# A change to a kernel

A Trainium2 kernel in Tile for eight cores. Each change is traced through the code before it is run; then its result is given, and at the end why.

## The inputs

From the reference program:

~~~python
D_MODEL = 2048
BATCH = 1
SEQ = 128
DEPTH = 1
DEC_BATCH = 1
DEC_SEQ = 512
PAST_LEN = 256
GRID_W = 64
N_HEADS = 16
N_KV_HEADS = 4
HEAD_DIM = 128
Q_GROUP = N_HEADS // N_KV_HEADS
ATTN_WIDTH = N_HEADS * HEAD_DIM
KV_WIDTH = N_KV_HEADS * HEAD_DIM
WINDOW = 128
BLOCK = 128
CONV_WIDTH = D_MODEL // 2
CONV_KERNEL = 31
N_EXPERTS = 16
D_EXPERT = D_MODEL // 2
EC_FACTOR = 2
ROPE_BASE = 10000.0
EPS = 1e-6
N_MOD = 6
NEG = -1e30
SPLITS = (2 * CONV_WIDTH,
          2 * CONV_WIDTH + ATTN_WIDTH,
          2 * CONV_WIDTH + ATTN_WIDTH + KV_WIDTH,
          2 * CONV_WIDTH + ATTN_WIDTH + 2 * KV_WIDTH,
          2 * CONV_WIDTH + ATTN_WIDTH + 2 * KV_WIDTH + D_MODEL)
IN_COLS = 2 * CONV_WIDTH + ATTN_WIDTH + 2 * KV_WIDTH + 2 * D_MODEL
kernel_name = "hybrid_diffusion_conformer_swa_ec_step"
_drawn_inputs = setup_float32
def setup_float32(seed: int = 0) -> dict:
    key = jax.random.key(0)
    ks = jax.random.split(key, 32)
    f32 = jnp.float32
    nrm = lambda k, shp, s: jax.random.normal(k, shp, f32) * s
    D = D_MODEL
    return {
        "x_prompt": nrm(ks[0], (BATCH, SEQ, D), 1.0),
        "x_sample": nrm(ks[1], (DEC_BATCH, DEC_SEQ, D), 1.0),
        "c": nrm(ks[2], (DEC_BATCH, D), 1.0),
        "cache_k": nrm(ks[3], (DEC_BATCH, DEPTH, PAST_LEN, N_KV_HEADS, HEAD_DIM), 1.0),
        "cache_v": nrm(ks[4], (DEC_BATCH, DEPTH, PAST_LEN, N_KV_HEADS, HEAD_DIM), 1.0),
        "c_ctx": nrm(ks[5], (D,), 1.0),
        "w_ada": nrm(ks[6], (DEPTH, D, N_MOD * D), 0.5 * D ** -0.5),
        "b_ada": nrm(ks[7], (DEPTH, N_MOD * D), 0.01),
        "norm1_g": 1.0 + nrm(ks[8], (DEPTH, D), 0.01),
        "w_in": nrm(ks[9], (DEPTH, D, IN_COLS), D ** -0.5),
        "conv_dw": nrm(ks[10], (DEPTH, CONV_KERNEL, CONV_WIDTH), CONV_KERNEL ** -0.5),
        "conv_dw_b": nrm(ks[11], (DEPTH, CONV_WIDTH), 0.01),
        "conv_ln_g": 1.0 + nrm(ks[12], (DEPTH, CONV_WIDTH), 0.01),
        "conv_ln_b": nrm(ks[13], (DEPTH, CONV_WIDTH), 0.01),
        "w_conv_out": nrm(ks[14], (DEPTH, CONV_WIDTH, D), CONV_WIDTH ** -0.5),
        "attn_sink": nrm(ks[15], (DEPTH, N_HEADS), 0.5),
        "w_attn_out": nrm(ks[16], (DEPTH, ATTN_WIDTH, D), ATTN_WIDTH ** -0.5),
        "w_out": nrm(ks[17], (DEPTH, D, D), D ** -0.5),
        "norm2_g": 1.0 + nrm(ks[18], (DEPTH, D), 0.01),
        "w_router": nrm(ks[19], (DEPTH, D, N_EXPERTS), D ** -0.5),
        "b_router": nrm(ks[20], (DEPTH, N_EXPERTS), 0.01),
        "w_exp_gate": nrm(ks[21], (DEPTH, N_EXPERTS, D, D_EXPERT), D ** -0.5),
        "w_exp_up": nrm(ks[22], (DEPTH, N_EXPERTS, D, D_EXPERT), D ** -0.5),
        "w_exp_down": nrm(ks[23], (DEPTH, N_EXPERTS, D_EXPERT, D), D_EXPERT ** -0.5),
        "final_norm_g": 1.0 + nrm(ks[24], (D,), 0.01),
    }
def setup_float32(seed=0):
    import zlib
    import numpy as np
    out = dict(_drawn_inputs(seed))
    spreads = {}
    factors = {'cache_k': 6.151,
     'cache_v': 5.115,
     'b_ada': 4.327,
     'norm1_g': 5.971,
     'conv_dw_b': 8.0,
     'conv_ln_g': 8.0,
     'conv_ln_b': 8.0,
     'attn_sink': 8.0,
     'norm2_g': 8.0,
     'b_router': 8.0,
     'final_norm_g': 5.661}
    for name, (base, spread) in spreads.items():
        noise = np.random.default_rng([zlib.crc32(name.encode()), seed]).standard_normal(out[name].shape)
        drawn = base * np.exp(spread * noise) if base else spread * noise
        out[name] = __import__('jax').numpy.asarray(drawn.astype(out[name].dtype))
    for name, factor in factors.items():
        out[name] = (out[name] * factor).astype(out[name].dtype)
    return out
def setup_inputs():
    return {k: jnp.asarray(v).astype(jnp.bfloat16) for k, v in setup_float32(0).items()}
~~~

## The kernel

This version passes the check below. Parts that the changes do not touch are left out, as marked.

~~~python
import numpy as np
import ml_dtypes
from concourse import mybir
import concourse.bass as bass
BF = mybir.dt.bfloat16
FH = mybir.dt.float16
F32 = mybir.dt.float32
FR = mybir.dt.float32r
A = mybir.AluOpType
AF = mybir.ActivationFunctionType
AX = mybir.AxisListType
ALL = ("core_a", "core_b", "hbm")
GROUPS = [list(range(8))]
D = 2048
EPS = 1e-6
SCALE = 128 ** -0.5
def input_shard_spec():
    return {
        "cache_k": (None, None, None, ("core_a", "core_b"), None),
        "cache_v": (None, None, None, ("core_a", "core_b"), None),
        "norm1_g": (None, ALL),
        "conv_dw": (None, None, ALL),
# ... lines 23 to 36 left out
def _consts():
# ... lines 38 to 43 left out
    for o in range(128):
        if o % 64 < 32:
            rot[o + 32, o] = -1.0
        else:
            rot[o - 32, o] = 1.0
    ident = np.eye(128)
# ... lines 50 to 58 left out
    cf = np.concatenate([ident, np.tile(np.arange(64.0), (128, 1)), sel], axis=1).astype(np.float32)
    cs = np.concatenate([np.cos(ang), np.sin(ang)], axis=1).astype(np.float32)
    return cb, cf, cs
def kernel(tc, ins, outs):
# ... lines 63 to 68 left out
    V, S, G, PE = nc.vector, nc.scalar, nc.gpsimd, nc.tensor
    with tc.sbuf_pool(name="sb", bufs=1) as sb, tc.sbuf_pool(name="mp", bufs=1) as mp, \
            tc.psum_pool(name="pb", bufs=3) as pbig, tc.psum_pool(name="psm", bufs=2) as psml:
        OA, OB, OC, OZ, OG, O1, O2, OR = 0, 20, 40, 52, 62, 77.5, 98, 138
        cur = {}
        def mt(name, shape, dt, off):
            return mp.tile(shape, dt, name=name, offset=int(off * 1024))
        def seq(region, base):
            cur[region] = base
        def mn(region, name, shape, dt):
            n = int(np.prod(shape[1:])) * (2 if dt in (BF, FH) else 4)
            n = (n + 31) // 32 * 32
            t = mp.tile(shape, dt, name=name, offset=int(cur[region] * 1024))
            cur[region] += n / 1024
            return t
        def big(name):
            return pbig.tile([128, 2, 512], F32, name=name, tag="big")
        def flat(t):
            return t[:].rearrange("p a b -> p (a b)")
        def small(name, dt=F32):
            return psml.tile([128, 512 if dt == F32 else 1024], dt, name=name, tag="sm")
        def ag(dst, src, pattern="R p f -> S p R f", **kw):
            return ag2([(dst, src, dict(repeat=pattern))])[0]
        def ag2(items):
            with tc.collective(replica_groups=GROUPS, shared_outs=[d for d, _, _ in items], sems=len(items)) as cc:
                trig = []
                for (d, s_, kw), sem in zip(items, cc.sems):
                    inc = cc.remote_dma_broadcast_einops(d, s_, remote_sem=sem, **kw)
                    trig.append(cc.last_trigger)
                    cc.wait_inc(sem, inc, acquire=[d])
            return trig
        def block(outs_):
            cm = tc.collective(replica_groups=GROUPS, shared_outs=outs_, sems=len(outs_))
            return cm, cm.__enter__()
        def bc(cc, i, dst, src, **kw):
            kw = kw or dict(repeat="R p f -> S p R f")
            inc = cc.remote_dma_broadcast_einops(dst, src, remote_sem=cc.sems[i], **kw)
            t = cc.last_trigger
            cc.wait_inc(cc.sems[i], inc, acquire=[dst])
            return t
        def sync_dep(i, on):
            tc.add_manual_dep(i.ins, on.ins.name,
                              mybir.DependencyInfo(mybir.DependencyClass.Sync, mybir.DependencyReason.DATA), reason="order")
        wq = []
        fence = [None]
        def wload(out, in_, window=3):
            i = nc.sync.dma_start(out=out, in_=in_)
            if len(wq) >= window:
                sync_dep(i, wq[-window])
            if fence[0] is not None:
                sync_dep(i, fence[0])
            wq.append(i)
        def wload2(v, src):
            h = v.shape[1] // 2
            wload(v[:, 0:h], src[:, 0:h])
            wload(v[:, h:], src[:, h:])
        def wslot(name, off, k=16):
            return mt(name, [128, k, 4096 // k], BF, off)
        cc2 = sb.tile([128, 2, 16], BF, name="cc2")
        S.dma_start(out=cc2[:, 0, :], in_=ins["c"][0].rearrange("(p j) -> p j", j=16))
        S.dma_start(out=cc2[:, 1, :], in_=ins["c_ctx"].rearrange("(p j) -> p j", j=16))
        brow = mt("brow", [1, 2, 256], BF, OG + 10)
        brow2 = mt("brow2", [1, 4, 256], BF, O2 + 38)
        n1row = mt("n1row", [1, 256], BF, OG + 11)
        xt = mt("xt", [128, 5, D], BF, OA)
        xorder = (4, 0, 1, 2, 3)
        def xload(t):
            src = ins["x_sample"][0, t * 128:(t + 1) * 128, :] if t < 4 else ins["x_prompt"][0]
            wload(xt[:, t, :], src)
        xload(4)
        cb = sb.tile([128, cb_np.shape[1]], BF, name="cb")
        S.dma_start(out=cb[:, 0:128], in_=cb_d[:, 0:128])
        S.dma_start(out=n1row[:], in_=ins["norm1_g"][:, :])
        def ada(m, off):
            t = wslot(f"wada{m}", off)
            wload2(t, ins["w_ada"][0].rearrange("(p j) n -> p j n", j=16)[:, :, bass.ds(pid * 256 + m * D, 256)])
            return t
        wa = {1: ada(1, O2), 0: ada(0, O2 + 8)}
        for m in range(2):
            nc.sync.dma_start(out=brow[:, m, :], in_=ins["b_ada"][:, bass.ds(pid * 256 + m * D, 256)])
        xload(0)
        xload(1)
        cf = sb.tile([128, cf_np.shape[1]], F32, name="cf")
        ident, mask_a, mask_b, neg_base = cb[:, 0:128], cb[:, 128:256], cb[:, 256:384], cb[:, 384:1280]
        identf, iota, sel = cf[:, 0:128], cf[:, 128:192], cf[:, 192:448]
        identh = sb.tile([128, 128], FH, name="identh")
        V.tensor_copy(identh[:], ident)
        ones = sb.tile([128, 2], BF, name="ones")
        G.memset(ones[:], 1.0)
        bsel = sb.tile([1, 4], BF, name="bsel")
        G.memset(bsel[:], 0.0)
        G.memset(bsel[:, 0:2], 1.0)
        nhalf = sb.tile([128, 5], F32, name="nhalf")
        G.memset(nhalf[:], -0.5)
        th = sb.tile([128, 2, 16], F32, name="th")
# ... lines 164 to 166 left out
        scx = sb.tile([128, 16, 4], FH, name="scx")
        V.tensor_copy(scx[:, :, 0:2].rearrange("p j c -> p c j"), th[:])
        V.tensor_tensor(scx[:, :, 2:4].rearrange("p j c -> p c j"), th[:], scx[:, :, 0:2].rearrange("p j c -> p c j"), A.subtract)
        ss1 = sb.tile([128, 5, 2], F32, name="ss1")
        rs1 = sb.tile([128, 5], F32, name="rs1")
        dg = mt("dg", [128, 6, 128], FH, OG + 12)
        def x_stats(t):
            ja = mt("junk", [128, 1024], BF, OB + (t % 2) * 4)
            jb = mt("junk", [128, 1024], BF, OB + (t % 2) * 4 + 2)
            S.activation(ja[:], xt[:, t, 0:1024], AF.Square, accum_out=ss1[:, t, 0:1])
            V.scalar_tensor_tensor(jb[:], xt[:, t, 1024:D], 1.0, xt[:, t, 1024:D], A.mult, A.mult, accum_out=ss1[:, t, 1:2])
            V.tensor_tensor(rs1[:, t:t + 1], ss1[:, t, 0:1], ss1[:, t, 1:2], A.add)
            V.tensor_scalar(rs1[:, t:t + 1], rs1[:, t:t + 1], 1.0 / D, EPS, A.mult, A.add)
            G.tensor_tensor(rs1[:, t:t + 1], rs1[:, t:t + 1], nhalf[:, 0:1], A.pow)
            V.tensor_scalar(dg[:, t, :], ident, rs1[:, t:t + 1], None, A.mult)
            if t == 4:
                V.scalar_tensor_tensor(dg[:, 5, :], ident, rs1[:, 4:5], dg[:, 4, :], A.mult, A.subtract)
        for t in xorder[:3]:
            x_stats(t)
        def mod_cols(ps, c0, m, h):
            for j in range(16):
                PE.matmul(ps[:, c0:c0 + 4], wa[m][:, j, h * 128:(h + 1) * 128], scx[:, j, :], start=j == 0, stop=False)
            b_ = brow[:, m] if m < 2 else brow2[:, m - 2]
            PE.matmul(ps[:, c0:c0 + 4], b_[:, h * 128:(h + 1) * 128], bsel[:], start=False, stop=True)
        psm = small("psm")
# ... lines 192 to 196 left out
        mc = sb.tile([128, 18], F32, name="mc")
        V.tensor_copy(mc[:], psm[:, 0:18])
        mcv = mc[:, 0:16].rearrange("p (m h l c) -> p m h l c", m=2, h=2, l=2)
        mod_mine = sb.tile([128, 2, 2, 2], F32, name="mod_mine")
        mt1 = sb.tile([128, 2, 2], F32, name="mt1")
# ... lines 202 to 205 left out
        mod_all = sb.tile([128, 8, 8], F32, name="mod_all")
# ... lines 207 to 210 left out
        wi = ins["w_in"][0].rearrange("(k p) n -> p k n", p=128)
        kva = mt("w_kva", [128, 2, 16, 128], BF, OR)
        w_kv, w_a = kva[:, 0], kva[:, 1]
        wload(w_kv, wi[:, :, bass.ds((pid % 2) * 512 + (pid // 2) * 128 + 4096, 128)])
        w_q = wslot("w_q", OR + 8)
        wload2(w_q, wi[:, :, bass.ds(pid * 256 + 2048, 256)])
        cs = mt("cs", [128, 2, 512], F32, O2 + 34)
        wload(cs[:].rearrange("p a b -> p (a b)"), cs_d[:, :])
        nc.sync.dma_start(out=cb[:, 128:], in_=cb_d[:, 128:])
        rot = sb.tile([128, 128], FR, name="rot")
        cw = sb.tile([34, 128], BF, name="cw")
        for i_, (lo, hi, nm) in enumerate(((0, 31, "conv_dw"), (31, 32, "conv_dw_b"), (32, 33, "conv_ln_g"), (33, 34, "conv_ln_b"))):
            nc.sync.dma_start(out=cw[lo:hi, :], in_=ins[nm][0] if i_ == 0 else ins[nm][:, :])
        w_gt = mt("w_gt", [128, 16, 128], BF, OR + 16)
        wload(w_gt, wi[:, :, bass.ds(pid * 128 + 1024, 128)])
        wload(w_a, wi[:, :, bass.ds(pid * 128, 128)])
        ck = sb.tile([128, 2, 128], BF, name="ck")
        nc.sync.dma_start(out=ck[:], in_=ins["cache_k"][0, 0, :, 0, :].rearrange("(b p) d -> p b d", p=128))
        cv = sb.tile([128, 2, 128], BF, name="cv")
        nc.sync.dma_start(out=cv[:], in_=ins["cache_v"][0, 0, :, 0, :].rearrange("(b p) d -> p b d", p=128))
        sink = sb.tile([128, 2], BF, name="sink")
        nc.sync.dma_start(out=sink[:], in_=ins["attn_sink"][:, :].to_broadcast([128, 2]))
        nc.sync.dma_start(out=cf[:], in_=cf_d[:, :])
        for m in range(2, 6):
            nc.sync.dma_start(out=brow2[:, m - 2, :], in_=ins["b_ada"][:, bass.ds(pid * 256 + m * D, 256)])
        w_ga = wslot("w_ga", OR + 24)
        wload2(w_ga, wi[:, :, bass.ds(pid * 256 + 5120, 256)])
        w_gb = wslot("w_gb", OR + 32)
        wload2(w_gb, wi[:, :, bass.ds(pid * 256 + 7168, 256)])
        for t in xorder[3:]:
            x_stats(t)
        hT = mt("hT", [128, 16, 640], FH, OB)
        hlo = mt("hlo", [128, 16, 128], FH, O1 + 16)
        hp = mt("hp", [128, 16, 128], F32, OG)
        for g in range(4):
# ... lines 246 to 257 left out
        for i in range(16):
# ... lines 259 to 263 left out
            if i % 8 in (1, 4, 6):
                V.tensor_scalar(hT[:, i, 0:512], ps[:, 0, :], s1, sh1, A.mult, A.add)
            else:
                S.activation(hT[:, i, 0:512], ps[:, 0, :], AF.Identity, bias=sh1, scale=s1)
        wa[2] = ada(2, OA)
        wa[3] = ada(3, OA + 8)
        w_co = mt("w_co", [128, 8, 256], BF, OR + 20)
        wload(w_co, ins["w_conv_out"][0].rearrange("(k p) n -> p k n", p=128))
        n2b = sb.tile([128, 256], BF, name="n2b")
        nc.sync.dma_start(out=n2b[:], in_=ins["norm2_g"][:, :].to_broadcast([128, 256]))
        fgb = sb.tile([128, 256], BF, name="fgb")
        nc.sync.dma_start(out=fgb[:], in_=ins["final_norm_g"][:].unsqueeze(0).to_broadcast([128, 256]))
        brb = sb.tile([128, 16], BF, name="brb")
        nc.sync.dma_start(out=brb[:], in_=ins["b_router"][:, :].to_broadcast([128, 16]))
        wrb = sb.tile([128, 2, 16], BF, name="wrb")
        nc.sync.dma_start(out=wrb[:], in_=ins["w_router"][0].rearrange("(h p) e -> p h e", p=128))
        wr = sb.tile([128, 2, 16], FR, name="wr")
        xs = sb.tile([128, 5, 256], BF, name="xs")
        nc.sync.dma_start(out=xs[:, 0:4, :], in_=ins["x_sample"][0].rearrange("(t p) d -> p t d", p=128)[:, :, bass.ds(pid * 256, 256)])
        nc.sync.dma_start(out=xs[:, 4, :], in_=ins["x_prompt"][0][:, bass.ds(pid * 256, 256)])
        def proj(w, c, name, lo=False):
            ps = big(name)
            for k in range(16):
                wt = w[:, k, c * 128:(c + 1) * 128]
                PE.matmul(ps[:, 0, :], wt, hT[:, k, 0:512], start=k == 0, stop=k == 15)
                PE.matmul(ps[:, 1, 0:128], wt, hT[:, k, 512:640], start=k == 0, stop=k == 15 and not lo)
                if lo:
                    PE.matmul(ps[:, 1, 0:128], wt, hlo[:, k, :], start=False, stop=k == 15)
            return flat(ps)[:, 0:640]
        V.tensor_copy(rot[:], cb[:, 1280:1408])
        kv_mine = mt("kv_mine", [128, 768], FH, OG + 13.5)
        ps = proj(w_kv, 0, "ps_kv", True)
        V.tensor_copy(kv_mine[:, 0:640], ps)
        V.tensor_tensor(kv_mine[:, 640:768], ps[:, 512:640], kv_mine[:, 512:640], A.subtract)
        kv_all = mt("kv_all", [128, 8, 768], FH, OC)
        ag(kv_all[:], kv_mine[:])
        seq("2", O2)
        qr = mn("2", "qr", [128, 2, 512], FR)
        rt_off = Poff = cur["2"]
        seq("2", O2 + 9)
        qf = mn("2", "qf", [128, 2, 512], FR)
        kf_off = O2 + 9
        qp = mn("2", "qp", [128, 2, 128], F32)
        kr = mn("2", "kr", [128, 512], FR)
        kp = mn("2", "kp", [128, 128], F32)
        kvsel = mn("2", "kvsel", [128, 2, 768], FH)
        vt = mn("2", "vt", [128, 5, 128], FH)
        ckT = mn("2", "ckT", [128, 256], FR)
        assert cur["2"] <= O2 + 24
        def rope(dst, raw, name, n):
            ps = small(name)
            PE.matmul(ps[:], rot[:], raw, start=True, stop=True)
            t2 = mt("rope_t", [128, 512], F32, rt_off)
            t1 = mt("rope_u", [128, 512], F32, rt_off + 2)
            V.tensor_tensor(t2[:], ps[:], cs[:, 1], A.mult)
            V.tensor_tensor(t1[:], raw, cs[:, 0], A.mult)
            V.tensor_tensor(dst, t1[:], t2[:], A.add)
        for h in range(2):
# ... lines 322 to 324 left out
            rope(qr[:, h, :], qf[:, h, :], f"ps_rq{h}", h)
        w_ao = wslot("w_ao", OR + 8)
        wload2(w_ao, ins["w_attn_out"][0].rearrange("(k p) n -> p k n", p=128))
        sinkf = sb.tile([128, 2], F32, name="sinkf")
# ... lines 329 to 337 left out
        V.tensor_tensor(kp[:], kvsel[:, 0, 512:640], kvsel[:, 0, 640:768], A.add)
        ps = small("ps_vt", FH)
        for t in range(5):
            PE.transpose(ps[:, t * 128:(t + 1) * 128], kvsel[:, 1, t * 128:(t + 1) * 128], identh[:])
        V.tensor_copy(vt[:].rearrange("p a b -> p (a b)"), ps[:, 0:640])
        stk = mt("stk", [128, 2, 4, 128], BF, O1 + 16)
        ps = small("ps_sk", FH)
        for r in range(8):
            PE.transpose(ps[:, r * 128:(r + 1) * 128], kv_all[:, r, 512:640], identh[:])
# ... lines 347 to 349 left out
        rows = sb.tile([128, 3, 2, 256], F32, name="rows")
        mcol = sb.tile([128, 4, 2, 2], F32, name="mcol")
        def mod_second(m):
            ps = small("ps_m")
            for h in range(2):
                mod_cols(ps, h * 4, m, h)
            m8 = sb.tile([128, 8], F32, name="m8", tag="m8", bufs=2)
            V.tensor_copy(m8[:], ps[:, 0:8])
            v = m8[:].rearrange("p (h l c) -> p h l c", h=2, l=2)
            V.tensor_tensor(mcol[:, m - 2], v[:, :, 0], v[:, :, 1], A.add)
        def mod_rows(q, m):
# ... lines 361 to 369 left out
            elif q == 1:
                for c in range(2):
                    V.scalar_tensor_tensor(rows[:, 1, c, :], pv[:, c, :], 1.0, n2b[:], A.add, A.mult)
            else:
                V.tensor_copy(rows[:, 2], pv)
        def mod_second_a():
            mod_rows(0, 2)
            mod_second(3)
            wa[4] = ada(4, OA)
            wa[5] = ada(5, OA + 8)
        mod_second_a()
        ps_cw = small("ps_cw", BF)
        PE.transpose(ps_cw[:, 0:34], cw[:], ident[0:34, 0:34])
        cwc = sb.tile([128, 34], F32, name="cwc")
        V.tensor_copy(cwc[:, 31:32], ps_cw[:, 31:32])
        for lo, hi in ((0, 31), (32, 34)):
            V.tensor_scalar(cwc[:, lo:hi], ps_cw[:, lo:hi], 0.5, None, A.mult)
        seq("1", O1)
        diag = mn("1", "diag", [128, 31, 128], BF)
        for k in range(31):
            V.tensor_scalar(diag[:, k, :], ident, cwc[:, k:k + 1], None, A.mult)
        zpad = mn("1", "zpad", [128, 700], FH)
        G.memset(zpad[:], 0.0)
        tg = mn("1", "tg", [128, 640], FH)
        zc = mn("1", "zc", [128, 640], F32)
        zch = mn("1", "zch", [128, 640], FH)
        zs_off = cur["1"]
        zsq = mn("1", "zsq", [128, 640], FH)
        zn = mn("1", "zn", [128, 640], F32)
        tz = mn("1", "tz", [128, 640], F32)
        assert cur["1"] <= O2, cur
        ps_gt = proj(w_gt, 0, "ps_gt")
        S.activation(tg[:], ps_gt, AF.Tanh, scale=0.5)
        ps_a = proj(w_a, 0, "ps_a")
        V.scalar_tensor_tensor(zpad[:, 15:527], tg[:, 0:512], 1.0, ps_a[:, 0:512], A.add, A.mult)
        V.scalar_tensor_tensor(zpad[:, 557:685], tg[:, 512:640], 1.0, ps_a[:, 512:640], A.add, A.mult)
        w_o = wslot("w_o", OR)
        mod_rows(1, 4)
        mod_rows(2, 5)
# ... lines 409 to 420 left out
        st_mine = sb.tile([128, 10], F32, name="st_mine")
        V.tensor_copy(st_mine[:], ps_st[:, 0:10])
        st_all = sb.tile([128, 8, 10], F32, name="st_all")
        zs_all = mt("zs_all", [128, 8, 640], FH, OZ)
        cm0, cc0 = block([st_all[:], zs_all[:]])
        bc(cc0, 0, st_all[:], st_mine[:])
        seq("g", OG)
        tga = mn("g", "tga", [128, 2, 640], FH)
        tgb = mn("g", "tgb", [128, 2, 640], FH)
        attm = mn("g", "attm", [128, 2, 640], FH)
        comb = mn("g", "comb", [128, 2, 640], FH)
        ccv = mn("g", "ccv", [128, 2, 640], F32)
        def gate_steps():
            for w, dst, nm in ((w_ga, tga, "ga"), (w_gb, tgb, "gb")):
                for c in range(2):
                    ps = big(f"ps_{nm}{c}")
                    for k in range(16):
                        wt = w[:, k, c * 128:(c + 1) * 128]
                        PE.matmul(ps[:, 0, :], wt, hT[:, k, 0:512], start=k == 0, stop=k == 15)
                        PE.matmul(ps[:, 1, 0:128], wt, hT[:, k, 512:640], start=k == 0, stop=k == 15)
                        yield
                    S.activation(dst[:, c, :], flat(ps)[:, 0:640], AF.Tanh, scale=0.5)
        gs = gate_steps()
        def filler(n):
            for _ in range(n):
                next(gs, None)
        def blk(j):
            return ([b for b in (j - 1, j, j + 1) if 0 <= b < 4], 2) if j < 4 else ([4], 0)
        def att_scores(n_, h, j):
            blocks, nctx = blk(j)
            nl = len(blocks)
            W = (nl + nctx) * 128
            w0 = 512 - nl * 128
            P = mt("P", [128, 640], FH, Poff + 1.25 * (n_ % 2))
            mx = sb.tile([128, 4], F32, name="mx", tag="mx", bufs=2)
            den = sb.tile([128, 2], F32, name="den", tag="den", bufs=2)
            sf = flat(big("ps_s"))
            if j < 4:
# ... lines 459 to 464 left out
                PE.matmul(sf[:, 512:768], qr[:, h, j * 128:(j + 1) * 128], ckT[:], start=True, stop=True)
            else:
                PE.matmul(sf[:, w0:512], qp[:, h, :], kp[:], start=True, stop=True)
            V.reduce_max(mx[:, 0:1], sf[:, w0:w0 + W], axis=AX.X)
# ... lines 469 to 476 left out
        def att_out(n_, h, j, P, W):
            blocks, nctx = blk(j)
            nl, nck = len(blocks), W // 128
            PT = mt("PT", [128, 5, 128], FH, Poff + 2.5 + 1.25 * (n_ % 2))
            ps = small("ps_pt", FH)
            for c in range(nck):
                PE.transpose(ps[:, c * 128:(c + 1) * 128], P[:, c * 128:(c + 1) * 128], identh[:])
            (V.tensor_copy if n_ % 2 else S.copy)(PT[:, 0:nck, :].rearrange("p c q -> p (c q)"), ps[:, 0:W])
            po = small("ps_av")
            for c in range(nck):
                v_c = vt[:, blocks[c], :] if c < nl else cv[:, c - nl, :]
                PE.matmul(po[:, 0:128], v_c, PT[:, c, :], start=c == 0, stop=c == nck - 1)
            S.copy(attm[:, h, j * 128:(j + 1) * 128], po[:, 0:128])
        def conv_norm():
            stt = sb.tile([128, 10], F32, name="stt")
            V.tensor_reduce(stt[:], st_all[:].rearrange("p r f -> p f r"), AX.X, A.add)
            V.tensor_scalar(stt[:], stt[:], 1.0 / 1024, None, A.mult)
            var = sb.tile([128, 5], F32, name="var")
            V.tensor_tensor(var[:], stt[:, 0:5], stt[:, 0:5], A.mult)
            V.tensor_tensor(var[:], stt[:, 5:10], var[:], A.subtract)
            lnab = sb.tile([128, 2, 5], F32, name="lnab")
            V.tensor_scalar(var[:], var[:], 0.0, EPS, A.max, A.add)
            G.tensor_tensor(lnab[:, 0, :], var[:], nhalf[:], A.pow)
            V.scalar_tensor_tensor(lnab[:, 1, :], stt[:, 0:5], -1.0, lnab[:, 0, :], A.mult, A.mult)
            for q in range(2):
                ps = big("ps_ln")
                for t in range(5):
                    PE.transpose(flat(ps)[:, t * 128:(t + 1) * 128], lnab[:, q, t:t + 1].to_broadcast([128, 128]), identf)
                V.tensor_tensor(zn[:], (zn if q else zc)[:], flat(ps)[:, 0:640], A.add if q else A.mult)
            V.tensor_scalar(zn[:], zn[:], cwc[:, 32:33], cwc[:, 33:34], A.mult, A.add)
            S.activation(tz[:], zn[:], AF.Tanh)
            zs = mt("zs", [128, 640], FH, zs_off)
            V.scalar_tensor_tensor(zs[:], tz[:], 1.0, zn[:], A.add, A.mult)
            bc(cc0, 1, zs_all[:], zs[:])
            cm0.__exit__(None, None, None)
        att_all = [mt(f"att_all{h}", [128, 8, 640], FH, O1 + 10 * h) for h in range(2)]
        order = [(h, j) for h in range(2) for j in (0, 1, 2, 3, 4)]
        prev = None
        for n_, (h, j) in enumerate(order):
            cur_ = (n_, h, j) + att_scores(n_, h, j)
            filler(7)
            if prev is not None:
                att_out(*prev)
                if prev[0] == 4:
                    bc(cc1, 0, att_all[0][:], attm[:, 0, :])
            if n_ == 1:
                conv_norm()
                cm1, cc1 = block([att_all[0][:], att_all[1][:]])
            prev = cur_
        filler(3)
        att_out(*prev)
        bc(cc1, 1, att_all[1][:], attm[:, 1, :])
        cm1.__exit__(None, None, None)
        filler(1000)
        sh2f = mcol[:, 1].rearrange("p h c -> p (h c)")
        sh2r = sb.tile([128, 4, 128], FR, name="sh2r")
        V.tensor_copy(sh2r[:], sh2f.unsqueeze(2).to_broadcast([128, 4, 128]))
        V.tensor_copy(wr[:], wrb[:])
        slots = [O2 + 24, OC, OA, OA + 8, OR + 24, OR + 32, OR + 16, OR + 8, O1, O1 + 8, OR, 16, 24, 32,
                 O2 + 24, OC, OA, OA + 8, O2, O2 + 8, OR + 24, OR + 32, OR + 16, OR + 8]
        ns = len(slots)
        npiece = [0]
        trig = {}
        def piece(name, k, src):
            t = mt(name, [128, k, 4096 // k], BF, slots[npiece[0] % ns])
            fence[0] = trig.get("h") if npiece[0] >= 11 else trig.get("comb1") if npiece[0] >= 7 else None
            npiece[0] += 1
            wload2(t, src)
            return t
        for c in range(2):
            ps = big("ps_co")
            for k in range(8):
                PE.matmul(ps[:, 0, :], w_co[:, k, c * 128:(c + 1) * 128], zs_all[:, k, 0:512], start=k == 0, stop=k == 7)
                PE.matmul(ps[:, 1, 0:128], w_co[:, k, c * 128:(c + 1) * 128], zs_all[:, k, 512:640], start=k == 0, stop=k == 7)
            V.scalar_tensor_tensor(ccv[:, c, :], tga[:, c, :], 1.0, flat(ps)[:, 0:640], A.add, A.mult)
        comb_all = [mt(f"comb_all{c}", [128, 8, 640], FH, OB + 10 * c) for c in range(2)]
        rt_all = mt("rt_all", [128, 8, 121], F32, O2 + 32)
        h_all = mt("h_all", [128, 8, 1280], BF, O2)
        GT_all = mt("GT_all", [128, 8, 640], BF, OZ)
        cm2, cc2_ = block([comb_all[0][:], comb_all[1][:], rt_all[:], h_all[:], GT_all[:]])
        ps_ao = [big("ps_ao0"), big("ps_ao1")]
        def ao(c, par):
            ps = ps_ao[c]
            for r_ in range(8):
                wt = w_ao[:, 2 * r_ + par, c * 128:(c + 1) * 128]
                PE.matmul(ps[:, 0, :], wt, att_all[par][:, r_, 0:512], start=r_ == 0 and par == 0, stop=r_ == 7 and par == 1)
                PE.matmul(ps[:, 1, 0:128], wt, att_all[par][:, r_, 512:640], start=r_ == 0 and par == 0, stop=r_ == 7 and par == 1)
        ao(0, 0)
        ao(1, 0)
        for c in range(2):
            ao(c, 1)
            tmpc = mt("tmpc", [128, 640], F32, OA + 16)
            V.scalar_tensor_tensor(tmpc[:], tgb[:, c, :], 1.0, flat(ps_ao[c])[:, 0:640], A.add, A.mult)
            V.tensor_tensor(comb[:, c, :], tmpc[:], ccv[:, c, :], A.add)
            trig[f"comb{c}"] = bc(cc2_, c, comb_all[c][:], comb[:, c, :])
        x1 = sb.tile([128, 5, 256], F32, name="x1")
        seq("g", OG)
        h_mine = mn("g", "h_mine", [128, 5, 256], BF)
        hTm = mn("g", "hTm", [128, 2, 640], FR)
        xe = mn("g", "xe", [128, 16, 2, 80], BF)
        hid = mn("g", "hid", [128, 2, 8, 80], BF)
        rt = sb.tile([128, 121], F32, name="rt")
        ps_o = [big(f"ps_o{i}") for i in range(3)]
        def wo(t, par):
            for r_ in range(8):
                PE.matmul(ps_o[t // 2][:, t % 2, 0:256], comb_all[par][:, r_, t * 128:(t + 1) * 128], w_o[:, 2 * r_ + par, :],
                          start=r_ == 0 and par == 0, stop=r_ == 7 and par == 1)
        for t in (4, 0, 1, 2, 3):
            wo(t, 0)
        for t in (4, 0, 1, 2, 3):
            c = t // 4
            wo(t, 1)
            ps = ps_o[t // 2][:, t % 2, :]
            tmp = mt("x1t", [128, 256], F32, OC + 10 + t % 2)
            hf = mt("hf", [128, 256], F32, O1 + 16 + t % 2)
            V.tensor_tensor(tmp[:], ps[:, 0:256], rows[:, 0, c, :], A.mult)
            V.tensor_tensor(x1[:, t, :], tmp[:], xs[:, t, :], A.add)
            V.tensor_tensor(hf[:], x1[:, t, :], rows[:, 1, c, :], A.mult)
            S.copy(h_mine[:, t, :], hf[:])
            jk = mt("jk", [128, 256], F32, O1 + 18 + t % 2)
            S.activation(jk[:], x1[:, t, :], AF.Square, accum_out=rt[:, 80 + t:81 + t])
            ps2 = small("ps_hT")
            for h in range(2):
                PE.transpose(ps2[:, h * 128:(h + 1) * 128], hf[:, h * 128:(h + 1) * 128], identf)
            S.copy(hTm[:, :, t * 128:(t + 1) * 128], ps2[:, 0:256].rearrange("p (h q) -> p h q", h=2))
        ps_lg = small("ps_lg")
        for c in range(2):
            for h in range(2):
                PE.matmul(ps_lg[:, 80 + c * 16:96 + c * 16], sh2r[:, h * 2 + c, :], wr[:, h, :], start=h == 0, stop=h == 1)
        for t in range(5):
            for h in range(2):
                PE.matmul(ps_lg[:, t * 16:(t + 1) * 16], hTm[:, h, t * 128:(t + 1) * 128], wr[:, h, :], start=h == 0, stop=h == 1)
        V.tensor_copy(rt[:, 0:80], ps_lg[:, 0:80])
        V.tensor_copy(rt[:, 85:117], ps_lg[:, 80:112])
        V.tensor_copy(rt[:, 117:121], sh2f)
        bc(cc2_, 2, rt_all[:], rt[:])
        trig["h"] = bc(cc2_, 3, h_all[:], h_mine[:].rearrange("p t d -> p (t d)"))
        rts = sb.tile([128, 117], F32, name="rts")
        V.tensor_reduce(rts[:], rt_all[:, :, 0:117].rearrange("p r f -> p f r"), AX.X, A.add)
        r2 = sb.tile([128, 5], F32, name="r2")
        V.tensor_scalar(r2[:], rts[:, 80:85], 1.0 / D, EPS, A.mult, A.add)
        G.tensor_tensor(r2[:], r2[:], nhalf[:], A.pow)
        cst = rts[:, 85:117].rearrange("p (c e) -> p c e", c=2)
        V.tensor_tensor(cst, cst, brb[:].unsqueeze(1).to_broadcast([128, 2, 16]), A.add)
        lg = sb.tile([128, 5, 16], F32, name="lg")
        V.tensor_tensor(lg[:], rts[:, 0:80].rearrange("p (t e) -> p t e", t=5), r2[:].unsqueeze(2).to_broadcast([128, 5, 16]), A.mult)
        V.tensor_tensor(lg[:, 0:4, :], lg[:, 0:4, :], rts[:, 85:101].unsqueeze(1).to_broadcast([128, 4, 16]), A.add)
        V.tensor_tensor(lg[:, 4, :], lg[:, 4, :], rts[:, 101:117], A.add)
        lmx = sb.tile([128, 5], F32, name="lmx")
        V.reduce_max(lmx[:], lg[:], axis=AX.X)
        V.tensor_tensor(lg[:], lg[:], lmx[:].unsqueeze(2).to_broadcast([128, 5, 16]), A.subtract)
        S.activation(lg[:], lg[:], AF.Exp)
        V.tensor_reduce(lmx[:], lg[:], AX.X, A.add)
        V.reciprocal(lmx[:], lmx[:])
        own = sb.tile([128, 5, 2], F32, name="own")
        V.tensor_tensor(own[:], lg[:, :, bass.ds(pid * 2, 2)], lmx[:].unsqueeze(2).to_broadcast([128, 5, 2]), A.mult)
        hgate = sb.tile([128, 5, 2], F32, name="hgate")
        V.tensor_scalar(hgate[:], own[:], 0.5, None, A.mult)
        rank = sb.tile([128, 5, 2], F32, name="rank")
        Er = mt("Er", [128, 4, 2, 64], BF, OC + 8)
        Gm = mt("Gm", [128, 4, 2, 64], BF, OC + 9)
        Erp = sb.tile([128, 2, 16], BF, name="Erp")
        Gp = sb.tile([128, 2, 32], BF, name="Gp")
        G.memset(Gp[:], 0.0)
        sh2v = rt_all[:, :, 117:121].rearrange("p r (h c) -> p r h c", c=2)
        shl = sb.tile([128, 2, 16], F32, name="shl")
        for c in range(2):
            V.tensor_copy(shl[:, c, :].rearrange("p (r h) -> p r h", h=2), sh2v[:, :, :, c])
        ps_B = [small(f"ps_B{e}") for e in range(2)]
        for e in range(2):
            for t in range(4):
                PE.transpose(ps_B[e][:, t * 128:(t + 1) * 128], own[:, t, e:e + 1].to_broadcast([128, 128]), identf)
        def lat_rank(e):
            for t in range(4):
                jr = mt("jr", [128, 512], BF, O2 + 38 + t % 2)
                V.scalar_tensor_tensor(jr[:], ps_B[e][:], own[:, t, e:e + 1], neg_base[:, 384 - 128 * t:896 - 128 * t], A.subtract, A.is_gt, accum_out=rank[:, t, e:e + 1])
                V.tensor_scalar(Er[:, t, e, :], iota, rank[:, t, e:e + 1], r2[:, t:t + 1], A.is_equal, A.mult)
        def lat_gather(e):
            pb = big("ps_xe")
            for i8 in range(2):
                ps = pb[:, i8, :]
                for i in range(8 * i8, 8 * i8 + 8):
                    R, h = i // 2, i % 2
                    for t in range(4):
                        o = t * 256 + h * 128
                        PE.matmul(ps[:, (i % 8) * 64:(i % 8 + 1) * 64], h_all[:, R, o:o + 128], Er[:, t, e, :], start=t == 0, stop=t == 3)
                V.tensor_tensor(xe[:, 8 * i8:8 * i8 + 8, e, 0:64], ps.rearrange("p (i s) -> p i s", i=8),
                                shl[:, 0, 8 * i8:8 * i8 + 8].unsqueeze(2).to_broadcast([128, 8, 64]), A.add)
        def expert_up(e, f4):
            wgt = []
            for nm in ("gate", "up"):
                for q in range(2):
                    c0 = (f4 * 2 + q) * 256
                    wgt.append(piece(f"we_{nm}{e}{f4}{q}", 16, ins["w_exp_" + nm][0, e].rearrange("(k p) n -> p k n", p=128)[:, :, c0:c0 + 256]))
            pss = [small("ps_g"), small("ps_u")]
            for gu in range(2):
                for f in range(4):
                    w = wgt[gu * 2 + f // 2]
                    for k in range(16):
                        PE.matmul(pss[gu][:, f * 80:(f + 1) * 80], w[:, k, (f % 2) * 128:(f % 2 + 1) * 128], xe[:, k, e, :], start=k == 0, stop=k == 15)
            tt = mt("tt", [128, 320], F32, O1 + 16 + 1.25 * f4)
            S.activation(tt[:], pss[0][:, 0:320], AF.Tanh, scale=0.5)
            V.scalar_tensor_tensor(tt[:], tt[:], 1.0, pss[0][:, 0:320], A.add, A.mult)
            V.tensor_tensor(hid[:, e, f4 * 4:f4 * 4 + 4, :].rearrange("p a b -> p (a b)"), tt[:], pss[1][:, 0:320], A.mult)
        lat_rank(0)
        ps_Bp = big("ps_Bp")
        for e in range(2):
            PE.transpose(ps_Bp[:, 0, e * 128:(e + 1) * 128], own[:, 4, e:e + 1].to_broadcast([128, 128]), identf)
        for e in range(2):
            jr = mt("jr", [128, 512], BF, O2 + 38 + e)
            V.scalar_tensor_tensor(jr[:, 0:128], ps_Bp[:, 0, e * 128:(e + 1) * 128], own[:, 4, e:e + 1], neg_base[:, 384:512], A.subtract, A.is_gt, accum_out=rank[:, 4, e:e + 1])
            V.tensor_scalar(Erp[:, e, :], iota[:, 0:16], rank[:, 4, e:e + 1], r2[:, 4:5], A.is_equal, A.mult)
        lat_gather(0)
        ps = big("ps_xep")
        for i in range(16):
            R, h = i // 2, i % 2
            o = 4 * 256 + h * 128
            PE.matmul(ps[:, 0, i * 32:(i + 1) * 32], h_all[:, R, o:o + 128], Erp[:].rearrange("p e s -> p (e s)"), start=True, stop=True)
        pv = ps[:, 0, :].rearrange("p (i e s) -> p i e s", i=16, e=2)
        for e in range(2):
            V.tensor_tensor(xe[:, :, e, 64:80], pv[:, :, e, :], shl[:, 1, :].unsqueeze(2).to_broadcast([128, 16, 16]), A.add)
        lat_rank(1)
        expert_up(0, 0)
        lat_gather(1)
        for e in range(2):
            for t in range(4):
                V.tensor_scalar(Gm[:, t, e, :], iota, rank[:, t, e:e + 1], hgate[:, t, e:e + 1], A.is_equal, A.mult)
            V.tensor_scalar(Gp[:, e, 0:16], iota[:, 0:16], rank[:, 4, e:e + 1], hgate[:, 4, e:e + 1], A.is_equal, A.mult)
        GT = mt("GT", [128, 640], BF, O2 + 36)
        G.memset(GT[:, 512:640], 0.0)
        ps = pbig.tile([128, 2, 1024], BF, name="ps_G", tag="big")[:, 0, :]
        for t in range(4):
            PE.transpose(ps[:, t * 128:(t + 1) * 128], Gm[:, t].rearrange("p e s -> p (e s)"), ident)
        PE.transpose(ps[0:64, 512:640], Gp[:].rearrange("p e s -> p (e s)"), ident)
        V.tensor_copy(GT[:, 0:512], ps[:, 0:512])
        V.tensor_copy(GT[0:64, 512:640], ps[0:64, 512:640])
        bc(cc2_, 4, GT_all[:], GT[:])
        cm2.__exit__(None, None, None)
        expert_up(0, 1)
        expert_up(1, 0)
        expert_up(1, 1)
        ye = mt("ye", [128, 8, 256], BF, O2 + 32)
        yep = mt("yep", [128, 8, 256], BF, O2 + 36)
        ye_r = mt("ye_r", [128, 8, 256], BF, OG)
        yep_r = mt("yep_r", [128, 8, 256], BF, OG + 4)
        ssf_all = sb.tile([128, 8, 5], F32, name="ssf_all")
        y_all = mt("y_all", [128, 5, 8, 256], FH, 16)
        cm4, cc4 = block([ye_r[:], yep_r[0:64], ssf_all[:]] + [y_all[:, t] for t in range(5)])
        G.memset(yep[:], 0.0)
        yef, yepf = ye[:].rearrange("p r d -> p (r d)"), yep[:].rearrange("p r d -> p (r d)")
        for n2 in range(2):
            wd = {}
            for n in (2 * n2, 2 * n2 + 1):
                for e in range(2):
                    wd[e, n] = piece(f"wd{e}{n}", 8, ins["w_exp_down"][0, e].rearrange("(k p) n -> p k n", p=128)[:, :, n * 512:(n + 1) * 512])
            ps = small("ps_yp")
            for k in range(8):
                for q in range(4):
                    e, n = q % 2, 2 * n2 + q // 2
                    PE.matmul(ps[32 * q:32 * q + 16, :], hid[:, e, k, 64:80], wd[e, n][:, k, :], start=k == 0, stop=k == 7, tile_position=(0, 32 * q))
            for q in range(4):
                e, n = q % 2, 2 * n2 + q // 2
                (V.tensor_copy if q % 2 else S.copy)(yepf[32 * e:32 * e + 16, n * 512:(n + 1) * 512], ps[32 * q:32 * q + 16, :])
            for n in (2 * n2, 2 * n2 + 1):
                ps = small("ps_y")
                for k in range(8):
                    for e in range(2):
                        PE.matmul(ps[64 * e:64 * e + 64, :], hid[:, e, k, 0:64], wd[e, n][:, k, :], start=k == 0, stop=k == 7, tile_position=(0, 64 * e))
                (V.tensor_copy if n % 2 else S.copy)(yef[:, n * 512:(n + 1) * 512], ps[:])
        bc(cc4, 1, yep_r[0:64], yep[0:64], rearrange="R P S F -> S P R F")
        bc(cc4, 0, ye_r[:], ye[:], rearrange="R P S F -> S P R F")
        x2 = mt("x2", [128, 5, 256], F32, OR)
        y = mt("y", [128, 5, 256], FH, OR + 5)
        ssf = sb.tile([128, 5], F32, name="ssf")
        for t in (4, 0, 1, 2, 3):
            c = t // 4
            ps = small("ps_c")
            for r in range(8):
                if t < 4:
                    PE.matmul(ps[:, 0:256], GT_all[:, r, t * 128:(t + 1) * 128], ye_r[:, r, :], start=r == 0, stop=r == 7)
                else:
                    PE.matmul(ps[:, 0:256], GT_all[0:64, r, 512:640], yep_r[0:64, r, :], start=r == 0, stop=r == 7)
            tmp = mt("x1t", [128, 256], F32, OC + 10 + t % 2)
            V.tensor_tensor(tmp[:], ps[:, 0:256], rows[:, 2, c, :], A.mult)
            V.tensor_tensor(x2[:, t, :], tmp[:], x1[:, t, :], A.add)
            V.tensor_tensor(y[:, t, :], x2[:, t, :], fgb[:], A.mult)
            jk = mt("jk", [128, 256], F32, O1 + 18 + t % 2)
            S.activation(jk[:], x2[:, t, :], AF.Square, accum_out=ssf[:, t:t + 1])
            if t != 3:
                bc(cc4, 3 + t, y_all[:, t], y[:, t, :])
        bc(cc4, 2, ssf_all[:], ssf[:])
        bc(cc4, 6, y_all[:, 3], y[:, 3, :])
        cm4.__exit__(None, None, None)
        rf = sb.tile([128, 5], F32, name="rf")
        V.tensor_reduce(rf[:], ssf_all[:].rearrange("p r f -> p f r"), AX.X, A.add)
        V.tensor_scalar(rf[:], rf[:], 1.0 / D, EPS, A.mult, A.add)
        G.tensor_tensor(rf[:], rf[:], nhalf[:], A.pow)
        yo = mt("yo", [128, 5, D], BF, O2)
        for t in range(5):
            src = y_all[:, t].rearrange("p r d -> p (r d)")
            V.tensor_scalar(yo[:, t, 0:1280], src[:, 0:1280], rf[:, t:t + 1], None, A.mult)
            S.activation(yo[:, t, 1280:], src[:, 1280:], AF.Copy, scale=rf[:, t:t + 1])
            dst = outs[1][0, t * 128:(t + 1) * 128, :] if t < 4 else outs[0][0]
            (nc.sync if t % 2 else S).dma_start(out=dst, in_=yo[:, t, :])
~~~

## The check

Each version is built for the chip and then run in the instruction-level simulator with its race detector on. The run must end, and the outputs must be finite and agree with the reference within bounds. A version can fail by a data race, a semaphore race, a deadlock, NaN or inf, wrong values, a read of memory that it has not written, or a refusal by the build. The simulator fills memory that was never written with NaN and refuses most reads of bytes that still belong to an earlier tile. Tile gives a tile its slot at its first write; tiles of one tag take their slots in the order in which the code first writes them, while other ready work may be reordered; a deadlock over slots is found when the kernel is built.

## Change 1, to the kernel above

~~~diff
--- before.py
+++ after.py
@@ -532,14 +532,14 @@
         sh2r = sb.tile([128, 4, 128], FR, name="sh2r")
         V.tensor_copy(sh2r[:], sh2f.unsqueeze(2).to_broadcast([128, 4, 128]))
         V.tensor_copy(wr[:], wrb[:])
-        slots = [O2 + 24, OC, OA, OA + 8, OR + 24, OR + 32, OR + 16, OR + 8, O1, O1 + 8, OR, 16, 24, 32,
-                 O2 + 24, OC, OA, OA + 8, O2, O2 + 8, OR + 24, OR + 32, OR + 16, OR + 8]
+        slots = [O2 + 24, OC, OA, OA + 8, O2 + 32, OR + 24, O2, O2 + 8, O2 + 16, OR + 32, OR + 16, OR + 8, O1, O1 + 8, OR,
+                 O2 + 24, OC, OA, OA + 8, 24, 32, O2 + 32, OR + 24, O2]
         ns = len(slots)
         npiece = [0]
         trig = {}
         def piece(name, k, src):
             t = mt(name, [128, k, 4096 // k], BF, slots[npiece[0] % ns])
-            fence[0] = trig.get("h") if npiece[0] >= 11 else trig.get("comb1") if npiece[0] >= 7 else None
+            fence[0] = trig.get("h") if npiece[0] >= 15 else trig.get("comb1") if npiece[0] >= 11 else None
             npiece[0] += 1
             wload2(t, src)
             return t
@@ -550,10 +550,9 @@
                 PE.matmul(ps[:, 1, 0:128], w_co[:, k, c * 128:(c + 1) * 128], zs_all[:, k, 512:640], start=k == 0, stop=k == 7)
             V.scalar_tensor_tensor(ccv[:, c, :], tga[:, c, :], 1.0, flat(ps)[:, 0:640], A.add, A.mult)
         comb_all = [mt(f"comb_all{c}", [128, 8, 640], FH, OB + 10 * c) for c in range(2)]
-        rt_all = mt("rt_all", [128, 8, 121], F32, O2 + 32)
-        h_all = mt("h_all", [128, 8, 1280], BF, O2)
+        rt_all = mt("rt_all", [128, 8, 121], F32, OA + 16)
         GT_all = mt("GT_all", [128, 8, 640], BF, OZ)
-        cm2, cc2_ = block([comb_all[0][:], comb_all[1][:], rt_all[:], h_all[:], GT_all[:]])
+        cm2, cc2_ = block([comb_all[0][:], comb_all[1][:], rt_all[:]])
         ps_ao = [big("ps_ao0"), big("ps_ao1")]
         def ao(c, par):
             ps = ps_ao[c]
@@ -565,7 +564,7 @@
         ao(1, 0)
         for c in range(2):
             ao(c, 1)
-            tmpc = mt("tmpc", [128, 640], F32, OA + 16)
+            tmpc = mt("tmpc", [128, 640], F32, OC + 8)
             V.scalar_tensor_tensor(tmpc[:], tgb[:, c, :], 1.0, flat(ps_ao[c])[:, 0:640], A.add, A.mult)
             V.tensor_tensor(comb[:, c, :], tmpc[:], ccv[:, c, :], A.add)
             trig[f"comb{c}"] = bc(cc2_, c, comb_all[c][:], comb[:, c, :])
@@ -610,7 +609,10 @@
         V.tensor_copy(rt[:, 85:117], ps_lg[:, 80:112])
         V.tensor_copy(rt[:, 117:121], sh2f)
         bc(cc2_, 2, rt_all[:], rt[:])
-        trig["h"] = bc(cc2_, 3, h_all[:], h_mine[:].rearrange("p t d -> p (t d)"))
+        cm2.__exit__(None, None, None)
+        h_all = mt("h_all", [128, 8, 1280], BF, OB)
+        cm3, cc3 = block([h_all[:], GT_all[:]])
+        trig["h"] = bc(cc3, 0, h_all[:], h_mine[:].rearrange("p t d -> p (t d)"))
         rts = sb.tile([128, 117], F32, name="rts")
         V.tensor_reduce(rts[:], rt_all[:, :, 0:117].rearrange("p r f -> p f r"), AX.X, A.add)
         r2 = sb.tile([128, 5], F32, name="r2")
@@ -648,7 +650,7 @@
                 PE.transpose(ps_B[e][:, t * 128:(t + 1) * 128], own[:, t, e:e + 1].to_broadcast([128, 128]), identf)
         def lat_rank(e):
             for t in range(4):
-                jr = mt("jr", [128, 512], BF, O2 + 38 + t % 2)
+                jr = mt("jr", [128, 512], BF, O1 + 16 + t % 2)
                 V.scalar_tensor_tensor(jr[:], ps_B[e][:], own[:, t, e:e + 1], neg_base[:, 384 - 128 * t:896 - 128 * t], A.subtract, A.is_gt, accum_out=rank[:, t, e:e + 1])
                 V.tensor_scalar(Er[:, t, e, :], iota, rank[:, t, e:e + 1], r2[:, t:t + 1], A.is_equal, A.mult)
         def lat_gather(e):
@@ -683,7 +685,7 @@
         for e in range(2):
             PE.transpose(ps_Bp[:, 0, e * 128:(e + 1) * 128], own[:, 4, e:e + 1].to_broadcast([128, 128]), identf)
         for e in range(2):
-            jr = mt("jr", [128, 512], BF, O2 + 38 + e)
+            jr = mt("jr", [128, 512], BF, O1 + 16 + e)
             V.scalar_tensor_tensor(jr[:, 0:128], ps_Bp[:, 0, e * 128:(e + 1) * 128], own[:, 4, e:e + 1], neg_base[:, 384:512], A.subtract, A.is_gt, accum_out=rank[:, 4, e:e + 1])
             V.tensor_scalar(Erp[:, e, :], iota[:, 0:16], rank[:, 4, e:e + 1], r2[:, 4:5], A.is_equal, A.mult)
         lat_gather(0)
@@ -702,7 +704,7 @@
             for t in range(4):
                 V.tensor_scalar(Gm[:, t, e, :], iota, rank[:, t, e:e + 1], hgate[:, t, e:e + 1], A.is_equal, A.mult)
             V.tensor_scalar(Gp[:, e, 0:16], iota[:, 0:16], rank[:, 4, e:e + 1], hgate[:, 4, e:e + 1], A.is_equal, A.mult)
-        GT = mt("GT", [128, 640], BF, O2 + 36)
+        GT = sb.tile([128, 640], BF, name="GT")
         G.memset(GT[:, 512:640], 0.0)
         ps = pbig.tile([128, 2, 1024], BF, name="ps_G", tag="big")[:, 0, :]
         for t in range(4):
@@ -710,17 +712,17 @@
         PE.transpose(ps[0:64, 512:640], Gp[:].rearrange("p e s -> p (e s)"), ident)
         V.tensor_copy(GT[:, 0:512], ps[:, 0:512])
         V.tensor_copy(GT[0:64, 512:640], ps[0:64, 512:640])
-        bc(cc2_, 4, GT_all[:], GT[:])
-        cm2.__exit__(None, None, None)
+        bc(cc3, 1, GT_all[:], GT[:])
+        cm3.__exit__(None, None, None)
         expert_up(0, 1)
         expert_up(1, 0)
         expert_up(1, 1)
-        ye = mt("ye", [128, 8, 256], BF, O2 + 32)
-        yep = mt("yep", [128, 8, 256], BF, O2 + 36)
+        ye = mt("ye", [128, 8, 256], BF, O1)
+        yep = mt("yep", [128, 8, 256], BF, O1 + 4)
         ye_r = mt("ye_r", [128, 8, 256], BF, OG)
         yep_r = mt("yep_r", [128, 8, 256], BF, OG + 4)
         ssf_all = sb.tile([128, 8, 5], F32, name="ssf_all")
-        y_all = mt("y_all", [128, 5, 8, 256], FH, 16)
+        y_all = mt("y_all", [128, 5, 8, 256], FH, OR)
         cm4, cc4 = block([ye_r[:], yep_r[0:64], ssf_all[:]] + [y_all[:, t] for t in range(5)])
         G.memset(yep[:], 0.0)
         yef, yepf = ye[:].rearrange("p r d -> p (r d)"), yep[:].rearrange("p r d -> p (r d)")
@@ -745,8 +747,8 @@
                 (V.tensor_copy if n % 2 else S.copy)(yef[:, n * 512:(n + 1) * 512], ps[:])
         bc(cc4, 1, yep_r[0:64], yep[0:64], rearrange="R P S F -> S P R F")
         bc(cc4, 0, ye_r[:], ye[:], rearrange="R P S F -> S P R F")
-        x2 = mt("x2", [128, 5, 256], F32, OR)
-        y = mt("y", [128, 5, 256], FH, OR + 5)
+        x2 = mt("x2", [128, 5, 256], F32, O1 + 8)
+        y = mt("y", [128, 5, 256], FH, O1 + 13)
         ssf = sb.tile([128, 5], F32, name="ssf")
         for t in (4, 0, 1, 2, 3):
             c = t // 4
~~~

### Trace

1. Hunks in order.
 - `slots`: the list of 24 weight offsets is changed. The fences become index >= 15 ("h") and >= 11 ("comb1").
 - `rt_all` goes from O2+32 to OA+16. `h_all` leaves cm2, which now has 3 outs and 3 semaphores.
 - `tmpc` goes from OA+16 to OC+8.
 - cm2 closes after `rt_all`. The new cm3 holds `h_all` (OB) and `GT_all`, on semaphores 0 and 1.
 - Both `jr` sites go from O2+38 to O1+16.
 - `GT` moves from mp into `sb`.
 - The `GT_all` broadcast uses cc3 index 1, and cm3 closes there.
 - `ye`/`yep` move to O1 and O1+4, `y_all` to OR.
 - `x2`/`y` move to O1+8 and O1+13.

2. Base addresses in KiB: OA 0, OB 20, OC 40, OZ 52, OG 62, O1 77.5, O2 98, OR 138. The slot list has 15 + 9 = 24 entries. Pieces number 4 x 4 from `expert_up` plus 2 x 4 `wd`, which is 24, so the modulo never wraps.

3. Pieces 0 to 3 sit at 122, 40, 0 and 8, as before. Piece 4 takes 130-138, where `cs` (132-136) and `brow2` (136-138) lived. `cs` is last used by the rotary steps and `brow2` by `mod_cols`, the latest through `mod_rows(2, 5)`; both precede in code. Piece 5 (162) follows `w_ga`, which `filler(1000)` finishes. Pieces 6, 7, 8 (98-122) cover `qr`, `P`, `PT`, `qf`, `kvsel`, `vt` and `ckT`, all dead once attention ends; `assert cur["2"] <= O2 + 24` bounds them at 122.

4. Piece 9 (170) follows `w_gb`; piece 10 (154-162) follows `w_gt` and `w_co` (158-162); piece 11 (146) follows `w_ao`. Pieces 12 and 13 (77.5-93.5) follow `att_all`, read by `ao`. Piece 14 (138) follows `w_o`, read by `wo`. Every last reader precedes the piece's write in code, so Tile's release dependency orders them.

5. Second visits: piece 15 reuses piece 0; 16 to 18 reuse 1 to 3. Pieces 19 and 20 take 24-40, inside `h_all` 20-40, whose last reader is `lat_gather(1)`. Pieces 21, 22, 23 reuse 4, 5, 6, all consumed by `expert_up(0, 1)`. Each predecessor is finished before any `wd` matmul exists, so no piece needs a slot that a later consumer holds.

6. Can a fence close a cycle? Piece 15 waits on `trig["h"]`, set by `bc(cc3, 0, ...)`, which precedes `expert_up(0, 0)` in code. That trigger needs `h_mine`, hence `wo`, hence `w_o` and the comb broadcasts, and none of those needs a piece. Pieces 11 to 14 wait on "comb1", triggered after `ao`. Piece 14's load waiting for `wo` also blocks no producer of `wo`. No cycle appears.

7. `h_all` is 8*1280*2 = 20480 bytes, 20-40, exactly over `comb_all[0]` (20-30) and `comb_all[1]` (30-40). Could a fast peer write `h_all` while this core still reads comb? `cm3, cc3 = block([h_all[:], GT_all[:]])` declares it a shared out after the last `wo(t, 1)`, and `mt` makes it depend on the comb tiles' release. The same entry mechanism protects `comb_all` over `hT`. With `h_all` left in cm2 this would have been a self-conflict; the split removes it.

8. Semaphore indices: cm2 uses 0, 1 and 2 of 3; cm3 uses 0 and 1 of 2; cm4 is unchanged at 0 to 7. Each has one increment source and one wait. The exit of cm2 comes after its third `bc`, and `cm3.__exit__` after `bc(cc3, 1, ...)`. No `bc` remains on cc2_ after its exit.

9. While cm2 is open, `rt_all` owns 16-19.78 (3872 bytes). `tmpc` used to be there, and its new place 48-50.5 keeps it clear. The older occupant there is `xt` (0-20), read by the statistics and the left-out transposes. `tmpc` now overlaps `kv_all` (40-52), last read by the selection and `stk` steps earlier, then x1t (even t, 50-51), `Er` (48) and `Gm` (49), all written after `tmpc` c=1 is consumed. Piece 1 ends at 48, so it is disjoint.

10. While cm3 is open, 20-40 and 52-62 must stay untouched. Writes then go to `xe`, `hid`, `Er`, `Gm`, `jr`, `tt`, `GT` and other `sb` tiles, and pieces 0 to 3, all elsewhere. `GT_all` follows `zs_all`, read by the `w_co` matmuls.

11. `jr` is 1 KiB at 93.5 or 94.5. `hf` was there, read by the copy and transposes before. `jk` starts at 95.5. `tt` f4=0 (93.5-94.75) is first written after `lat_rank(1)`, which precedes `expert_up(0, 0)`. Piece 13 stops at 93.5. This closes.

12. cm4: `y_all` is 5*8*256*2 = 20 KiB at 138-158, over pieces 14, 11 and 10, all used by the end of `expert_up(1, 1)`, before cm4 is entered. Live `wd` pieces lie at 40, 0, 8, 24, 32, 130, 162 and 98, all disjoint. `ye`, `yep` (77.5-85.5) follow piece 12; `x2` (85.5-90.5) and `y` (90.5-93) follow piece 13. `yo` (98-118) follows pieces 23, 7 and 8.

13. `yep`: the memset covers all of it before copies to rows 0-15 and 32-47, so `yep[0:64]` is fully written. `GT` likewise: columns 512-640 get the memset first, then rows 0-63.

14. Space: `GT` adds 1280 bytes to `sb`. The mp pool reaches 178 KiB = 182272 bytes. The printed `sb` tiles, padded to 32 bytes, are: `rows` 6144, `x1` 5120, `cb` 2816 (to column 1408), `xs` 2560, `sh2r` 2048, `cf` 1792, `GT` 1280, then `rot`, `ck`, `cv`, `n2b`, `fgb`, `rt` at 512 each, `rts` 480, and about 3800 of small ones. The sum is about 29120. With mp that is about 211392, against roughly 208 KiB = 212992 usable by the Trainium skill's SBUF size section. About 1600 bytes remain for any `sb` tiles in left-out lines, which cannot be counted. The printed lines fit.

15. Weighing: arithmetic is unchanged and every moved buffer has its last reader ahead of its new writer. The riskiest access is the remote write of `h_all` onto `comb_all`, closed by the `block([h_all[:], GT_all[:]])` entry after `wo`. The residual doubt is the `sb` margin, then an unseen builder rule. The forecast is a pass.

Verdict before the run: it passes the check (chance of passing: 80 in 100).

### Result

The version passed the check.

## Why change 1 passed

A near version deadlocked:

~~~text
concourse.bass_interp.DeadlockException: Deadlock detected!
Tile wd03_2772 (needed by I-2773, InstDMACopy from kernel.py::115) is waiting for a slot of tag 'offset=165888 bytes=8192 bufs=1 align_bytes=32' of pool 'mp' (bufs=1); live tiles on the bytes of that tag's free slots: y_all_2677.
If tiles on the same bytes must be live at the same time, give one of them other bytes, for example with offset= or a larger ring window.
Core 0, ins I-2777, InstDMACopy from kernel.py::115 deadlocked waiting for instruction I-2773, InstDMACopy from kernel.py::115 to complete in instruction I-2777
[cut]
~~~

From that version to this one:

~~~diff
--- before.py
+++ after.py
@@ -723,5 +723,5 @@
         yep_r = mt("yep_r", [128, 8, 256], BF, OG + 4)
         ssf_all = sb.tile([128, 8, 5], F32, name="ssf_all")
-        y_all = mt("y_all", [128, 5, 8, 256], FH, OR + 20)
+        y_all = mt("y_all", [128, 5, 8, 256], FH, OR)
         cm4, cc4 = block([ye_r[:], yep_r[0:64], ssf_all[:]] + [y_all[:, t] for t in range(5)])
         G.memset(yep[:], 0.0)
~~~

The place most easily broken is the bytes of `y_all`. `cm4, cc4 = block([ye_r[:], yep_r[0:64], ssf_all[:]] + [y_all[:, t] for t in range(5)])` puts its first use in the code ahead of the loads of the down-projection pieces. It can be released only after `yo` reads it. `yo` needs the `y` broadcasts, which need `ye_r`, hence `ye`, hence every `wd` piece. So no `wd` slot may touch `y_all`.

`y_all = mt("y_all", [128, 5, 8, 256], FH, OR)` keeps this: 20 KiB at 138-158. The eight `wd` pieces, indices 16 to 23, start at 40, 0, 8, 24, 32, 130, 162 and 98 KiB, 8 KiB each. None overlaps.

The near version differs only in `OR + 20`, which is 158-178. Its message names the pair: `wd03` waits for offset 165888 (162 KiB, `OR + 24`, index 22), and the live tile is `y_all_2677`. The rule, that a tile waits while a live tile holds its bytes, comes from the message. The code closes the cycle.

`h_all` over `comb_all` is kept right by opening `cm3` after the last `wo(t, 1)`.

On a chip. No chip run of this version is shown, and a pass in the simulator leaves that open.

The trace in hindsight. The forecast was right. Step 12 decided it: it put `y_all` at 138-158, listed all eight `wd` offsets and found them disjoint. Step 15 instead ranked `h_all` over `comb_all` as riskiest; the near run points at `y_all`.

Step 8 is false in "one increment source": all eight cores push, each adding 2 or more to the receiver's semaphore, and `cc.wait_inc` declares the count.

Step 14's sum recounts to about 29.1 KB of `sb`. Its doubt about unseen tiles is settled for the build by the pass. Step 3's last use of `brow2`, through `mod_rows`, rested partly on left-out lines. Step 3 is false in that `filler(1000)` finishes `w_ga`: `gate_steps` yields 64 times, the first 32 for `w_ga`, so the ten `filler(7)` calls of the attention loop already exhaust it; the order it concludes still holds. Step 7's claim about `h_all` left in `cm2` is not run.

To carry over. When a buffer listed in a collective's shared outs is moved, compare its bytes with every tile written or read between the opening of the block and the buffer's last read, above all tiles that its own data depends on.
